# A change to a kernel

A Trainium2 kernel in Tile. Each change is traced through the code before it is run; then its result is given, and at the end why.

## The inputs

From the reference program:

~~~python
D_MODEL = 1024
BATCH = 1
SEQ = 512
DEPTH = 1
D_MIX = D_MODEL
ATTN_WIDTH = D_MIX // 2
HEAD_DIM = 64
N_HEADS = ATTN_WIDTH // HEAD_DIM
CONV_WIDTH = D_MIX - ATTN_WIDTH
CONV_GROUPS = CONV_WIDTH // HEAD_DIM
CONV_K = 31
D_IN = 3 * ATTN_WIDTH + N_HEADS + 2 * CONV_WIDTH
D_FF = int(math.ceil((8 * D_MODEL / 3) / 256) * 256)
Q_BLOCK = 128
N_MOD = 6
EPS = 1e-6
DEPTH_2 = 2
N_A_LAYERS = DEPTH_2 // 2
N_B_LAYERS = DEPTH_2 - N_A_LAYERS
M_EXPAND = 2
M_D_INNER = M_EXPAND * D_MODEL
M_HEADDIM = 64
M_HEADS = M_D_INNER // M_HEADDIM
M_GROUPS = 4
M_D_STATE = 128
M_D_CONV = 4
M_CHUNK = 128
M_CONV_DIM = M_D_INNER + 2 * M_GROUPS * M_D_STATE
M_IN_DIM = 2 * M_D_INNER + 2 * M_GROUPS * M_D_STATE + M_HEADS
SB_HEAD_DIM = 64
SB_HEADS = D_MODEL // SB_HEAD_DIM
SB_WIDTH = SB_HEADS * SB_HEAD_DIM
SB_BLOCK = 128
_drawn_inputs = setup_inputs
def setup_inputs(seed=0):
    out = dict(first_inputs(seed))
    for name, value in second_inputs(seed + 1).items():
        if name != "x":
            out[name + "_2"] = value
    return out
def setup_inputs(seed=0):
    import zlib
    import numpy as np
    out = dict(_drawn_inputs(seed))
    spreads = {}
    factors = {'conv_b': 8.0,
     'conv_ln_g': 3.706,
     'conv_ln_b': 8.0,
     'mix_pre_g': 2.847,
     'mix_post_g': 3.576,
     'ffn_pre_g': 2.721,
     'ffn_post_g': 4.053,
     'ada_b': 3.491,
     'ada_b_2': 4.789,
     'norm_g_2': 2.669,
     'm_conv_b_2': 8.0,
     'm_d_2': 11.914,
     'm_norm_g_2': 4.145,
     'kv_ada_b_2': 8.0,
     'kv_norm_g_2': 8.0}
    for name, (base, spread) in spreads.items():
        noise = np.random.default_rng([zlib.crc32(name.encode()), seed]).standard_normal(out[name].shape)
        drawn = base * np.exp(spread * noise) if base else spread * noise
        out[name] = __import__('jax').numpy.asarray(drawn.astype(out[name].dtype))
    for name, factor in factors.items():
        out[name] = (out[name] * factor).astype(out[name].dtype)
    return out
~~~

## The kernel

This version passes the check below. Parts that the changes do not touch are left out, as marked.

~~~python
from contextlib import ExitStack, nullcontext
from itertools import zip_longest
import concourse.bass as bass
import concourse.tile as tile
from concourse import mybir
from concourse._compat import with_exitstack
F32 = mybir.dt.float32
F32R = mybir.dt.float32r
I32 = mybir.dt.int32
BF16 = mybir.dt.bfloat16
AF = mybir.ActivationFunctionType
ALU = mybir.AluOpType
AX = mybir.AxisListType
P = 128
S = 512
D = 1024
NT = S // P
KD = D // P
# ... lines 19 to 23 left out
LAG = 2
# ... lines 25 to 48 left out
    def __init__(self, w, k0, nk, c0, nc, big=False, whole=False):
        self.src = w[k0 * P : (k0 + nk) * P, c0 : c0 + nc].rearrange("(k p) c -> p k c", p=P)
        self.nk, self.nc, self.big, self.whole = nk, nc, big, whole
# ... lines 52 to 56 left out
class Out:
    def __init__(self, b, w, ktiles, acts, big=()):
# ... lines 59 to 70 left out
    def steps(self, ts, ks, ahead=0):
        def step(t, hf, i):
            b = self.b
            if t not in self.pss:
                self.pss[t] = [b.psum("pa" if t < 2 else "ps") for _ in range(2)]
            while self.nsplit <= i:
                with b.prio("osplit"):
                    self.split(self.nsplit)
            wh, wl = b.take(self.units[i])
            if self.nsplit <= min(ks[-1] + ahead, self.n - 1):
                with b.prio("osplit"):
                    self.split(self.nsplit)
            sp, j = self.sp[i // 2], i % 2
            tb, cs = slice(t * P, (t + 1) * P), slice(hf * 512, hf * 512 + 512)
            b.mm3(self.pss[t][hf], sp[:, j, tb], sp[:, 2 + j, tb], wh[:, 0, cs], wl[:, 0, cs], i == 0, i == self.n - 1)
            if t == NT - 1 and hf == 1:
                b.drop(self.units[i])
        for t in ts:
            self.next[t] = ks[-1] + 1
        return [lambda t=t, hf=hf, i=i: step(t, hf, i) for t in ts for hf in (0, 1) for i in ks]
    def last(self, t):
        return self.steps([t], range(self.next[t], self.n))
    def rest(self, i0):
        steps = []
# ... lines 95 to 97 left out
class Body:
# ... lines 99 to 105 left out
        self.bp = pool("bp", 2)
# ... lines 107 to 110 left out
        self.ps = pool("ps", 4, space=bass.MemoryType.PSUM)
# ... lines 112 to 125 left out
    def wait(self, i, prev):
        self.tc.add_manual_dep(i, prev.name, mybir.DependencyInfo(
            mybir.DependencyClass.Sync, mybir.DependencyReason.DATA), reason="wait")
# ... lines 129 to 135 left out
    def behind(self, n, m):
        ins = self.instructions()
# ... lines 138 to 141 left out
    def run(self, *lists):
        order = [((i + 0.5) / len(l), n, f) for n, l in enumerate(lists) for i, f in enumerate(l)]
        for _, _, f in sorted(order, key=lambda o: o[:2]):
            f()
            self.pump()
# ... lines 147 to 149 left out
    def at(self, name, steps):
        def f(step):
            with self.prio(name):
                step()
        return [lambda step=step: f(step) for step in steps]
# ... lines 155 to 162 left out
    def nm(self, s):
        self.uid += 1
        return f"{s}_{self.uid}"
    def psum(self, tag="ps"):
        return self.ps.tile([P, 512], F32, tag=tag, name=self.nm(tag))
    def w512(self, dt=F32):
        return self.wk.tile([P, 512], dt, tag="w512", name=self.nm("w"))
    def big(self, dt=F32):
        return self.lp.tile([P, 4, 512], dt, tag="big", name=self.nm("b"))
    def small(self, n=1):
        t = self.sm.tile([P, 8], F32, tag="sm", name=self.nm("sm"))
        return t[:, 0:n]
    def add(self, u):
        self.plan.append(u)
# ... lines 177 to 181 left out
    def load(self, upto=None):
        while self.nload < (len(self.plan) if upto is None else upto) and self.nraw < NRAW:
            u = self.plan[self.nload]
            t = self.rawp.tile([P, 1024], F32, tag="raw", name=self.nm("raw"))
# ... lines 186 to 188 left out
            u.at = self.clock
            self.nload += 1
            self.nraw += 1
    def split(self, u):
# ... lines 193 to 195 left out
        if u.whole:
            w = self.whip.tile([P, 1024], F32, tag="whi", name=self.nm("whi"))
            self.ring += 1
            nc.scalar.copy(w[:, :n], u.raw)
            u.parts = r(w), None
            return
        if u.big:
            b = self.big(F32R).rearrange("p a b -> p (a b)")
            hi, lo = b[:, 0:1024], b[:, 1024:2048]
        else:
            hi = self.whip.tile([P, 1024], F32R, tag="whi", name=self.nm("whi"))
            lo = self.wlop.tile([P, 1024], F32R, tag="wlo", name=self.nm("wlo"))
            self.ring += 1
        nc.scalar.copy(hi[:, :n], u.raw)
# ... lines 210 to 214 left out
    def advance(self):
# ... lines 216 to 218 left out
        if isinstance(u, Unit) and not u.big and self.ring == NRING:
# ... lines 220 to 232 left out
    def pump(self):
# ... lines 234 to 241 left out
        if self.nsplit < len(self.plan):
            u = self.plan[self.nsplit]
            if self.clock >= u.at + DMA_STEPS[isinstance(u, Sums)] and self.advance():
                self.load()
    def after(self, n, f):
        self.delayed.append([n, f])
# ... lines 248 to 254 left out
    def drop(self, *us):
        self.ring -= sum(not u.big for u in us)
    def mm3(self, ps, lh, ll, rh, rl, first, last):
        mm = self.nc.tensor.matmul
        mm(ps, lhsT=lh, rhs=rh, start=first, stop=False)
        mm(ps, lhsT=lh, rhs=rl, start=False, stop=False)
        mm(ps, lhsT=ll, rhs=rh, start=False, stop=last)
    def proj_f(self, w, c0, ncol, act, evac):
        steps = []
        for u0 in range(0, ncol, 256):
            un = min(256, ncol - u0)
            kk = 4 if un > 128 else KD
            units = [self.add(Unit(w, k0, kk, c0 + u0, un)) for k0 in range(0, KD, kk)]
            for j0 in range(0, un, P):
                box = []
                def step(k, j0=j0, m=min(P, un - j0), kk=kk, un=un, u0=u0, units=units, box=box):
                    if k == 0:
                        box.append(self.psum("pa"))
                    wh, wl = self.take(units[k // kk])
                    a = act()
                    self.mm3(box[0][:m, :], wh[:, k % kk, j0 : j0 + m], wl[:, k % kk, j0 : j0 + m],
                             a[0][k // 4][:, k % 4, :], a[1][k // 4][:, k % 4, :], k == 0, k == KD - 1)
                    if j0 + m == un and k % kk == kk - 1:
                        self.drop(units[k // kk])
                    if k == KD - 1:
                        with self.prio("evac"):
                            evac((u0 + j0) // P, box[0])
                steps += [lambda k=k, f=step: f(k) for k in range(KD)]
        return steps
    def proj_32(self, w, c0, act, bias, evac):
        nc = self.nc
        u = self.add(Unit(w, 0, KD, c0, 32, whole=True))
        box = []
        def step(k0):
            if k0 == 0:
                box.append(self.psum("pa"))
            w, _ = self.take(u)
            a = act()
            for j in range(2):
                for k in range(k0, k0 + 4):
                    o = 32 * (k - k0)
                    nc.tensor.matmul(box[0][o : o + 32, :], lhsT=w[:, k, :], rhs=a[j][k // 4][:, k % 4, :].bitcast(F32),
                                     start=k0 + j == 0, stop=k0 + j == 5)
            if k0 == 4:
                self.drop(u)
# ... lines 300 to 306 left out
        return [lambda: step(0), lambda: step(4)], out
    def proj_t(self, w, c0, act, evac, first=False):
        units = [self.add(Unit(w, k0, 2, c0, 512, big=first and k0 < 4)) for k0 in range(0, KD, 2)]
        pss = {}
        def step(t, k):
            if k == 0:
                pss[t] = self.psum("pa")
            a = act()
            wh, wl = self.take(units[k // 2])
            tb = slice(t * P, (t + 1) * P)
            self.mm3(pss[t], a[0][k // 4][:, k % 4, tb], a[1][k // 4][:, k % 4, tb], wh[:, k % 2, :], wl[:, k % 2, :],
                     k == 0, k == KD - 1)
            if t == NT - 1 and k % 2 == 1:
                self.drop(units[k // 2])
            if k == KD - 1:
                if first:
                    self.late.append(lambda: evac(t, pss[t]))
                else:
                    with self.prio("evac_t"):
                        evac(t, pss[t])
        if first:
            return [[lambda t=t, k=k: step(t, k) for k in range(KD)] for t in range(NT)]
        return [lambda t=t, k=k + i: step(t, k) for k in range(0, KD, 2) for t in range(NT) for i in (0, 1)]
    def consts(self):
# ... lines 331 to 334 left out
        nc.gpsimd.affine_select(out=self.ident, in_=self.ident, pattern=[[-1, P]], base=0, channel_multiplier=1,
                                compare_op=ALU.is_equal, fill=0.0)
        self.identb = t([P, P], BF16, "identb")
        nc.vector.tensor_copy(self.identb, self.ident)
        self.own = t([P, S], BF16, "own")
        nc.vector.memset(self.own[:, : S - P], 0.0)
        nc.vector.tensor_copy(self.own[:, S - P :], self.ident)
# ... lines 342 to 346 left out
        nc.gpsimd.affine_select(out=mf, in_=zf, pattern=[[-1, P]], base=0, channel_multiplier=1,
                                compare_op=ALU.is_ge, fill=NEG)
# ... lines 349 to 351 left out
        nc.gpsimd.affine_select(out=self.U, in_=self.ones, pattern=[[1, P]], base=0, channel_multiplier=-1,
                                compare_op=ALU.is_ge, fill=0.0)
        self.E4 = t([P, 32], F32, "E4")
        nc.gpsimd.memset(self.E4, 1.0)
        for b in range(0, P, 32):
            nc.gpsimd.affine_select(out=self.E4[b : b + 32, :], in_=self.E4[b : b + 32, :], pattern=[[-1, 32]], base=0,
                                    channel_multiplier=1, compare_op=ALU.is_equal, fill=0.0)
# ... lines 359 to 361 left out
        for b in (0, 32):
            nc.gpsimd.affine_select(out=e[b : b + 32, :], in_=e[b : b + 32, :], pattern=[[-1, 32]], base=0,
                                    channel_multiplier=1, compare_op=ALU.is_equal, fill=0.0)
# ... lines 365 to 375 left out
        def f(ps=None):
# ... lines 377 to 380 left out
    def bcast_row(self, row):
        t = self.bp.tile([P, D], F32, tag="bc", name=self.nm("bc"))
# ... lines 383 to 389 left out
    def ada_sums(self, w, c0, c, fin):
        nc = self.nc
        box = {}
        def step(k):
            def f(raw):
                if k == 0:
                    self.summing = True
                    box["a"] = self.bp.tile([P, D], F32, tag="bc", name=self.nm("acc"))
                acc, ck = box["a"], c[:, k : k + 1]
                if k == 0:
                    nc.vector.tensor_scalar(acc, raw, ck, None, ALU.mult)
                else:
                    nc.vector.scalar_tensor_tensor(acc, raw, ck, acc, ALU.mult, ALU.add)
                if k == KD - 1:
                    self.after(16, lambda: fin(acc))
            return f
        return [Sums(w, k, c0, step(k)) for k in range(KD)]
    def ada_cols(self, w, c0, c, bias, gain, name):
        nc = self.nc
        def fin(acc):
            ps = self.psum()
            with self.prio("colsum"):
                for j in range(KD):
                    self.colsum(ps[:, j : j + 1], [acc[:, j * P : (j + 1) * P]])
            g = self.cp.tile([P, KD], F32, name=name, tag=name)
            b = self.v[bias]
            if gain is None:
                nc.vector.tensor_tensor(g, ps[:, :KD], b, ALU.add)
            else:
                nc.vector.scalar_tensor_tensor(g, ps[:, :KD], 1.0, b, ALU.add, ALU.add)
# ... lines 420 to 422 left out
        return self.ada_sums(w, c0, c, fin)
    def ada_row(self, w, c0, brow, grow, c, name):
        nc = self.nc
        def fin(acc):
# ... lines 427 to 435 left out
            def row():
# ... lines 437 to 441 left out
                nc.scalar.copy(s, ps)
# ... lines 443 to 445 left out
                self.after(24, done)
            def done():
                if grow is not None:
                    nc.gpsimd.tensor_tensor(G, acc, G, ALU.mult)
                self.mods[name] = acc if grow is None else G
                self.summing = False
            self.after(8, bias)
            self.after(16, row)
        return self.ada_sums(w, c0, c, fin)
    def squares(self, src, scale, dst):
        junk = self.junkp.tile([P, 512], BF16, tag="junk", name=self.nm("junk"))
# ... lines 457 to 468 left out
    def rsqrt(self, m, new):
        nc = self.nc
        i, y, u, mh = new(), new(), new(), new()
        steps = [
# ... lines 473 to 476 left out
        steps += 3 * [
# ... lines 478 to 481 left out
        return y, steps
    def as_row(self, c):
        ps = self.psum()
# ... lines 485 to 488 left out
    def new_h(self):
        return [[self.big(F32R) for _ in range(2)] for _ in range(2)]
    def block(self, t, pss, gate, norm, mod=None, h=None, keep=None):
# ... lines 492 to 495 left out
        ys, ss, rs, xn, pt = [], [], {}, [], []
        def a():
            for hf in range(2):
                if norm:
                    ss.append(self.small())
                    self.squares(pss()[hf], 1.0 / 32.0, ss[hf])
                ys.append(self.w512())
                nc.vector.tensor_tensor(ys[hf], pss()[hf], gate()[:, hs[hf]], ALU.mult)
        def b():
            rs[0] = self.small()
            return self.rstd2(*ss, rs[0]) if norm else []
        def c():
# ... lines 508 to 514 left out
            ss[:] = s2
        def d(y=None):
            rs[1] = self.small() if y is None else y
            return self.rstd2(*ss, rs[1])
        def e():
            for i in range(2):
                xn.append(self.w512())
# ... lines 522 to 525 left out
        def r():
            for i in range(2):
# ... lines 528 to 530 left out
                pt.append(ps.rearrange("p (k c) -> p k c", k=4))
        def f():
            G, Sh = (self.mods[n] for n in mod)
            y = [v.rearrange("p (k c) -> p k c", k=4) for v in xn]
            for k in range(4):
# ... lines 536 to 541 left out
                if k == 3:
                    for i in range(2):
                        hi, lo = h()[0][i][:, :, tb], h()[1][i][:, :, tb]
                        nc.scalar.copy(hi, y[i])
                        nc.gpsimd.tensor_tensor(lo, y[i], hi.bitcast(F32), ALU.subtract)
            if keep is not None:
                for i in range(2):
                    (nc.scalar.copy, nc.vector.tensor_copy)[i](keep()[i][:, :, tb], pt[i])
        return dict(a=a, b=b, c=c, d=d, e=e, r=r, f=f)
    def boundary(self, out, gate, norm, mod, h, first, keep=None):
        nc = self.nc
        st = [self.block(t, lambda t=t: out.pss[t], gate, norm, mod, h, keep) for t in range(NT)]
        nc.scalar.activation(self.small(), self.ones[:, 0:1], AF.Sqrt, scale=0.0)
        for s in BOUNDARY.split():
            kind, t = s[0], int(s[1])
            with self.prio("b" + kind):
                if kind == "m":
                    self.run(out.last(t))
                elif kind == "p":
                    self.run(first[t])
                elif kind == "n":
                    self.side(st[t]["d"]() if t >= 0 else [], st[t + 1]["b"]() if t + 1 < NT else [])
                elif kind == "b":
                    self.side(st[t]["b"]())
                elif kind == "d":
                    self.side(st[t]["d"]())
                elif kind == "l":
# ... lines 569 to 587 left out
    def stack(self, hi, lo, src, r, scale=None):
        nc = self.nc
        if scale is None:
            nc.scalar.copy(hi, src[r : r + 64, :])
# ... lines 592 to 598 left out
    def stack_k(self, ks, kx, src, e):
        h, l = slice(64 * e, 64 * e + 64), slice(64 - 64 * e, 128 - 64 * e)
        self.stack(ks[h, e, :], ks[l, e, :], src, 64 * e)
        for a, b in ((h, l), (l, h)):
            self.nc.sync.dma_start(kx[a, e, :].bitcast(F32), ks[b, e, :].bitcast(F32))
    def qk(self, ps, qs, ks, kx, t, mask, extra=None):
        nc = self.nc
        N = (t + 1) * P
        tb = slice(t * P, N)
        nc.tensor.matmul(ps[:, :N], lhsT=qs[:, tb], rhs=ks[:, :N], start=True, stop=False)
        if mask is not None:
            nc.tensor.matmul(ps[:, tb], lhsT=self.identb, rhs=mask, start=False, stop=False)
        if extra is not None:
            nc.tensor.matmul(ps[:, :N], lhsT=extra[0], rhs=extra[1][:, :N], start=False, stop=False)
        nc.tensor.matmul(ps[:, :N], lhsT=qs[:, tb], rhs=kx[:, :N], start=False, stop=True)
    def probs(self):
        a, b, c, d, e = (self.w512() for _ in range(5))
        return [[a[:, 384:512], c[:, 0:256], a[:, 0:384], d], [b[:, 384:512], c[:, 256:512], b[:, 0:384], e]]
    def pv(self, Ps, v, c0, done, tag="pa"):
        nc = self.nc
        box, pts, copies = {}, {}, {}
        def trans(s, e):
            N = S - s * P
# ... lines 622 to 648 stand in the diff
        act = lambda: self.h
        h = self.h = self.new_h()
        got = {}
        keep = lambda n: lambda j, ps: got.__setitem__(n, ps)
        cu = []
        for k in range(KD):
            cu.append(self.add(Unit(w, k, 1, 1544 + P, 7 * P)))
        c3 = self.proj_f(w, 1544, P, act, keep("val"))
        self.sums = (self.ada_cols(A["ada_w"][0], 4 * D, self.c1, "bG2", "gG2", "G2")
                     + self.ada_cols(A["ada_w"][0], 3 * D, self.c1, "bS2", None, "S2")
                     + self.ada_row(A["ada_w"][0], 2 * D, A["ada_b"][:, 2 * D : 3 * D], A["mix_post_g"], self.c1, "g1"))
        v = []
        pv = self.proj_t(w, 1024, act, lambda t, ps: nc.scalar.copy(v[0][:, t, :], ps))
        lf = []
        def ef(ps):
            f = self.w512()[:, :32]
            f4 = f.rearrange("p (c n) -> p c n", c=NT)
            nc.vector.tensor_reduce(f4, ps[:, :, 0:8, :], AX.X, ALU.add)
            L = self.log1p_exp(f, 32)
            nc.vector.scalar_tensor_tensor(f, f, 0.0, L, ALU.min, ALU.subtract)
            lf.append(f)
        pf, f1 = self.proj_32(w, 1536, act, lambda: self.b_f, ef)
        X, Y, Q = [], [], []
        for i in range(4):
            def eq(j, ps):
                X.append(self.big(F32R))
                if not Y:
                    Y.append(self.big(F32R))
                for e in (0, 1):
                    self.stack_q(X[-1][:, e, :], ps, e)
            def ek(j, ps, i=i):
                for e in (0, 1):
                    self.stack_k(X[-1][:, 2:4, :], Y[0][:, 2 * (i % 2) : 2 * (i % 2) + 2, :], ps, e)
            self.rate = RATE[i]
            Q.append((self.proj_f(w, i * P, P, act, eq), self.proj_f(w, 512 + i * P, P, act, ek)))
        self.rate = 1
        y, at = [], []
        out = Out(self, A["w_o"][0], [4, 5, 6, 7, 0, 1, 2, 3],
                  lambda k: at[0][:, k, :] if k < 4 else y[0][:, k - 4, :], big=range(4))
        assert not self.sums
        yield
        def sigmoid(gate):
            sg = self.w512()
            nc.scalar.activation(sg, gate, AF.Sigmoid)
            return sg
        ud = [self.dram.tile([P, S + 4], F32, name=f"u{ct}", tag=f"u{ct}") for ct in range(4)]
        taps = []
        def conv(ct, val, sg):
# ... lines 697 to 699 left out
            u4 = self.big()
            loads = [nc.sync.dma_start(u4[32 * s : 32 * s + 32, :, :],
                                       ud[ct][:, 1 + s : 1 + s + S].rearrange("(g c) x -> c g x", g=4))
                     for s in range(4)]
            def products():
                ps = self.psum()
                with self.prio("conv_mm"):
                    for m in range(8):
                        for g in range(4):
                            i = nc.tensor.matmul(ps[32 * g : 32 * g + 32, 4 * m :], lhsT=taps[ct // 2][:, ct % 2, 7 - m, g, :],
                                                 rhs=u4[:, g, : S - 4 * m], start=m == 0, stop=m == 7)
                            if m == g == 0:
                                for l in loads:
                                    self.wait(i.ins, l.ins)
                nc.scalar.activation(yc[:, ct, :], ps, AF.Identity, bias=self.v_conv_b[:, ct : ct + 1])
            return products
        def diagonals():
            w4 = self.conv_w.rearrange("p (m t g) -> p m t g", m=8, t=4)
            for i in range(2):
                taps.append(self.big().rearrange("p a b -> p (a b)").rearrange("p (t m g c) -> p t m g c", t=2, m=8, g=4))
# ... lines 720 to 727 left out
        for k in range(KD):
            wh, wl = self.take(cu[k])
            self.drop(cu[k])
            if k == KD - 1:
                yc = self.big()
                y.append(yc)
            self.advance()
            self.load()
            if k == 1:
                self.ada_raw(KD - 1)
            hk, lk = h[0][k // 4][:, k % 4, :], h[1][k // 4][:, k % 4, :]
            prods = [(j, a, b) for a, b in ((wh, hk), (wl, hk), (wh, lk)) for j in (0, 4, 1, 5, 2, 6, 3)]
            if k + 2 < KD:
                self.first_sums(k + 2, 0)
            for i, (j, a, b) in enumerate(prods):
                if i == AHEAD and k + 1 < KD:
# ... lines 744 to 746 left out
                    if k + 2 < KD:
                        self.first_v(k + 2)
                        self.first_sums(k + 2, 1)
                nc.tensor.matmul(acc[j], lhsT=a[:, 0, j * P : j * P + P], rhs=b, start=k == 0 and i < 7,
                                 stop=k == KD - 1 and i >= 14)
                if k == KD - 1 and i >= 14 and j in (3, 4, 5, 6):
                    sg = sigmoid(acc[j])
                    if j > 3:
                        tp.append(conv(j - 3, acc[j - 4], sg))
            if k == KD - 2:
# ... lines 757 to 765 left out
        tp.append(conv(0, got["val"], sg))
        self.stage = "fox"
        v.append(self.big())
# ... lines 769 to 781 left out
                                           ALU.mult, ALU.subtract)
        self.run(Q[0][0][:4])
        self.urgent(f1)
        self.run(Q[0][0][4:] + Q[0][1][:4], tp[3:])
        self.urgent(f2)
        self.run(Q[0][1][4:])
        at.append(self.big())
        pr = {}
        def scores(i):
            pr[i] = Ps, rs, ri = self.probs(), self.small(8), self.small(8)
            def step(t, e):
                N = (t + 1) * P
                hh = 2 * i + e
                ps = self.psum()
                self.qk(ps, X[i][:, e, :], X[i][:, 2 + e, :], Y[0][:, 2 * (i % 2) + e, :], t, self.mask_le,
                        (self.E[:, hh : hh + 1].to_broadcast([P, P]), hl))
                nm = self.small()
# ... lines 799 to 807 stand in the diff
                for t in range(NT):
                    for e in (0, 1):
                        nc.tensor.matmul(row[64 * e : 64 * e + 64, t * P : (t + 1) * P], rhs=self.ident,
                                         lhsT=pr[i][2][:, 2 * t + e : 2 * t + e + 1].to_broadcast([P, 64]),
                                         start=True, stop=True)
                R = self.w512()
                nc.scalar.copy(R, row)
                nc.vector.tensor_tensor(at[0][:, i, :], ps, R, ALU.mult)
            return self.pv(lambda: pr[i][0], v[0], i * P, done, tag)
        main = [q for i in range(1, 4) for q in Q[i]]
        box = {}
        def mean():
            s = [self.w512(), self.w512()]
            nc.gpsimd.tensor_tensor(s[0], yc[:, 0, :], yc[:, 1, :], ALU.add)
            nc.vector.tensor_tensor(s[1], yc[:, 2, :], yc[:, 3, :], ALU.add)
            nc.gpsimd.tensor_tensor(s[0], s[0], s[1], ALU.add)
# ... lines 824 to 834 left out
        def factor():
# ... lines 836 to 840 left out
            r, steps = self.rsqrt(m, lambda: self.small(4))
            self.side(steps)
            box["r"] = self.w512()
            nc.scalar.copy(box["r"], self.as_row(r))
# ... lines 845 to 851 left out
        for i in range(3):
            self.run(main[2 * i], self.at("attend", attend(i - 1)) if i else self.at("ln", ln[:6]))
            self.run(main[2 * i + 1], self.at("scores", scores(i)) + idle, self.at("ln", ln[6:]) if i == 0 else [])
        self.run(out.steps((0, 1), (0, 1)), self.at("attend_last", attend(2, "ps")))
        self.run(out.steps((0, 1), (2, 3)), self.at("scores_last", scores(3)) + idle)
        self.run(out.steps((0, 1), (4, 5)), self.at("attend_last", attend(3, "ps")))
        self.run(out.steps((2, 3), range(4)))
        self.h = self.new_h()
        self.boundary(out, lambda: self.mods["g1"], True, ("G2", "S2"), act, self.first["ffn"])
    def ffn(self):
        nc, A = self.nc, self.A
        w = A["w_ffn_in"][0]
        a2, kw = A["ada_w_2"], A["kv_ada_w_2"]
        F = 2816
        g, gt, box = [], {}, {}
# ... lines 867 to 870 left out
        def eut(t, ps):
# ... lines 872 to 875 left out
            nc.scalar.copy(g[0][:, :, t * P : (t + 1) * P], pt.rearrange("p (j c) -> p j c", j=4))
        self.first["ffn"] = self.proj_t(w, 0, act, egt, first=True)
        self.sums = (self.ada_row(A["ada_w"][0], 5 * D, A["ada_b"][:, 5 * D : 6 * D], A["ffn_post_g"], self.c1, "g2")
                     + self.ada_cols(a2[0], D, self.c2, "bGm", "gGm", "Gm")
                     + self.ada_cols(a2[0], 0, self.c2, "bSm", None, "Sm")
                     + self.ada_cols(kw, D, self.c2, "bGk", "gGk", "Gk")
                     + self.ada_cols(kw, 0, self.c2, "bSk", None, "Sk"))
        ut = self.proj_t(w, F, act, eut)
        main = []
        for u0 in range(512, F, 256):
# ... lines 886 to 889 left out
            def eu(j, ps, gs=gs, u0=u0):
                i = u0 // P + j
                if i // 4 == len(g):
                    g.append(self.big())
                nc.vector.tensor_tensor(g[i // 4][:, i % 4, :], ps, gs[j], ALU.mult)
            main += self.proj_f(w, u0, 256, act, eg) + self.proj_f(w, F + u0, 256, act, eu)
# ... lines 896 to 899 left out
        g.append(self.big())
# ... lines 901 to 904 left out
        self.boundary(out, lambda: self.mods["g2"], True, ("Gm", "Sm"), act, self.first["mamba"])
    def mamba(self):
# ... lines 907 to 913 left out
        def ez(g):
            def f(t, ps):
                if t == 0:
                    z[g] = self.big()
                nc.scalar.activation(z[g][:, t, :], ps, AF.Silu)
            return f
        def conv(idx, dst):
            def f(j, ps):
# ... lines 922 to 924 left out
                for d in (1, 2, 3):
                    m = (3 - d) * 24 + i
                    nc.vector.scalar_tensor_tensor(cv[:, d:], ps[:, : S - d], mw()[:, m : m + 1], cv[:, d:],
# ... lines 928 to 930 left out
        def dst(g):
            def f(j):
                if j == 0:
                    xsT[g] = self.big()
                return xsT[g][:, j, :]
            return f
        def pxbc(g):
            return (self.proj_f(w, 4096 + g * P, P, act, conv(16 + g, lambda j: BC[0][:, 2 * (g % 2), :]))
                    + self.proj_f(w, 4608 + g * P, P, act, conv(20 + g, lambda j: BC[0][:, 2 * (g % 2) + 1, :]))
                    + self.proj_f(w, 2048 + g * 512, 512, act, conv(4 * g, dst(g))))
        self.first["mamba"] = self.proj_t(w, 0, act, ez(0), first=True)
        QT = []
        def edt(ps):
            qt = self.w512().rearrange("p (n k) -> p n k", n=4)
            QT.append(qt)
            dt = self.w512()[:, :P]
            nc.vector.tensor_reduce(dt.rearrange("p (c n) -> p c n", c=NT), ps, AX.X, ALU.add)
# ... lines 948 to 952 left out
        self.sums = (self.ada_row(a2[0], 2 * D, A["ada_b_2"][0:1, 2 * D :], None, self.c2, "gm")
                     + self.ada_cols(a2[1], D, self.c2, "bGs", "gGs", "Gs")
                     + self.ada_cols(a2[1], 0, self.c2, "bSs", None, "Ss"))
        main = [pxbc(0)]
        for g in range(1, 4):
            main.append((self.proj_t(w, (g - 1) * 512, act, ez(g - 1)) if g > 1 else []) + pxbc(g))
        main.append(self.proj_t(w, 3 * 512, act, ez(3)))
# ... lines 960 to 963 left out
        BC.append(self.big())
        self.run(pdt)
        cum = self.w512()[:32, :]
        cumd = self.dram.tile([1, 32 * S], F32, name="cumd", tag="cumd")
# ... lines 968 to 983 left out
        def dt3():
# ... lines 985 to 987 left out
            nc.scalar.copy(cum, ps[:32, :])
# ... lines 989 to 998 left out
        def ssd(g):
# ... lines 1000 to 1004 left out
            def scores():
                ps = self.psum()
                for cs in cs_:
                    nc.tensor.matmul(ps[:, cs], lhsT=B()[:, cs], rhs=C()[:, cs], start=True, stop=True)
                box["sc"] = self.w512()
                nc.scalar.copy(box["sc"], ps)
            def parts(a, hi, lo):
                nc.scalar.copy(hi, a)
                nc.gpsimd.tensor_tensor(lo, a, hi.bitcast(F32), ALU.subtract)
            def bt():
# ... lines 1015 to 1017 left out
                box["CB"] = t = self.big(F32R)
                nc.scalar.copy(t[:, 0, :384], ps[:, :384])
# ... lines 1020 to 1023 left out
            def rows(i):
                box["M", i] = self.big()
                nc.sync.dma_start(box["M", i].rearrange("p a b -> p (a b)"),
                                  cumd[0:1, (2 * g + i) * 4 * S : (2 * g + i + 1) * 4 * S].partition_broadcast(P))
            def decay(i):
# ... lines 1029 to 1031 left out
                nc.gpsimd.affine_select(out=m4, in_=m4, pattern=[[0, NT], [1, P]], base=0, channel_multiplier=-1,
                                        compare_op=ALU.is_ge, fill=-NEG)
# ... lines 1034 to 1037 left out
            def xs(c):
                if c == 0:
                    box["y"] = self.big()
# ... lines 1041 to 1052 left out
            def diag(c):
                py = self.psum()
                with self.prio("diag_mm"):
                    for i in range(8):
                        for t in (0, 64):
# ... lines 1058 to 1060 left out
                            if i == t == 0 and c == 0:
                                self.wait(m.ins, box["decayed"].ins)
                nc.vector.tensor_tensor(box["y"][:, c, :], py, box["xD", c], ALU.add)
            def off(c):
                po = self.psum()
                t = box["CB"]
                self.mm3(po, t[:, 2, cs_[c]], t[:, 3, cs_[c]], *box["sp", c - 1], True, True)
                yo = self.w512()
                nc.vector.tensor_tensor(r3(yo), r3(po), q(2, c), ALU.mult)
                y = box["y"][:, c, :]
                nc.gpsimd.tensor_tensor(y, y, yo, ALU.add)
            def state(c):
# ... lines 1073 to 1077 left out
                if c == 0:
                    nc.scalar.copy(new, pu)
# ... lines 1080 to 1084 left out
            def gate(c):
                if c == 0:
                    box["ss"] = self.small(4)
                y = box["y"][:, c, :]
                nc.vector.tensor_tensor(y, y, z[g][:, c, :], ALU.mult)
                self.squares(y, 512.0 ** -0.5, box["ss"][:, c : c + 1])
            def factor():
                m = self.small(4)
                nc.vector.tensor_scalar(m, box["ss"], EPS, None, ALU.add)
                box["r"], steps = self.rsqrt(m, lambda: self.small(4))
                self.side(steps)
                yT.append(self.big())
# ... lines 1097 to 1099 left out
            def trans(c):
                y = box["y"][:, c, :]
                ps = self.psum()
                for j in range(4):
                    nc.tensor.transpose(ps[:, j * P : (j + 1) * P], y[:, j * P : (j + 1) * P], self.ident)
                nc.scalar.copy(yT[g][:, :, cs_[c]], ps.rearrange("p (j c) -> p j c", j=4))
            L = lambda f, *a: self.at(f.__name__, [lambda: f(*a)])[0]
            s = [L(rows, 0), L(rows, 1), L(scores), L(bt), L(xs, 0)] + [L(decay, i) for i in range(8)]
            s.insert(-2, L(state, 0))
# ... lines 1109 to 1115 left out
                    s += [L(state, c)]
            e = [L(gate, c) for c in range(NT)] + [L(factor), L(norm, 0)]
            for c in range(NT):
                e += ([L(norm, c + 1)] if c + 1 < NT else []) + [L(trans, c)]
            return s, e
        for g in range(3):
            s, e = ssd(g)
            self.run(main[g + 1], s + e)
        s, e = ssd(3)
        self.run(main[4], s)
        self.run(out.steps((0, 1), range(4)), e)
        self.run(out.steps((2, 3), range(4), 2))
        self.run(out.rest(4))
        self.h = self.new_h()
        self.xnT = [self.big(), self.big()]
        self.boundary(out, lambda: self.mods["gm"], False, ("Gk", "Sk"), act, self.first["sb"], lambda: self.xnT)
    def sb(self):
# ... lines 1133 to 1169 stand in the diff
                    h4[i][k // 4] = self.big(F32R)
            g, s = self.mods["Gs"][:, k : k + 1], self.mods["Ss"][:, k : k + 1]
            y = self.w512()
            nc.scalar.activation(y, self.xnT[k // 4][:, k % 4, :], AF.Identity, scale=g, bias=s)
# ... lines 1174 to 1189 stand in the diff
                nc.vector.tensor_tensor_scan(R[:, 0:N][:, ::-1], R[:, 0:N][:, ::-1], self.own[:, S - N : S][:, ::-1], 0.0,
# ... lines 1191 to 1218 stand in the diff
        def end(t):
            st = self.block(t, lambda: out.pss[t], lambda: gate, False)
            st["a"]()
            st["c"]()
            r = self.small()
            for f in st["d"](r):
                f()
            o = [self.w512(), self.w512()]
            hs = [slice(0, 512), slice(512, 1024)]
            nc.gpsimd.tensor_tensor(o[0], self.x[:, t, hs[0]], fg[:, hs[0]], ALU.mult)
            nc.scalar.mul(o[0], o[0], r)
            nc.vector.scalar_tensor_tensor(o[1], self.x[:, t, hs[1]], r, fg[:, hs[1]], ALU.mult, ALU.mult)
            for i in range(2):
                nc.sync.dma_start(self.out[0, t * P : (t + 1) * P, hs[i]], o[i])
        self.run(out.steps((0,), (6, 7)))
        end(0)
        self.run(out.steps((1,), (6, 7)))
        end(1)
        self.run(out.steps((2,), range(8)))
        end(2)
        self.run(out.steps((3,), range(8)))
        end(3)
    def startup(self):
# ... lines 1242 to 1246 left out
        nc.scalar.dma_start(st[8:24, 0:P], rows(ab[:, 0 : 2 * D]))
# ... lines 1248 to 1257 left out
        def ada_raw(k):
            v = raws[k] = self.big().rearrange("p a (k c) -> p (a k) c", c=256)
            for b in (0, 1):
                nc.sync.dma_start(v[:, :, b * P : (b + 1) * P],
                                  aw[:, b * D + k * P : b * D + k * P + P].rearrange("(k p) c -> p k c", p=P))
        raws, accs = {}, {}
        for k in range(KD - 1):
# ... lines 1265 to 1282 left out
        ps = self.psum()
# ... lines 1284 to 1290 left out
        xT = [self.big(), self.big()]
        ss = [self.small(4), self.small(4)]
        for t in range(NT):
# ... lines 1294 to 1297 left out
            self.squares(self.x[:, t, 0:512], 1.0 / 32.0, ss[0][:, t : t + 1])
            nc.vector.scalar_tensor_tensor(self.w512(), self.x[:, t, 512:1024], 1.0 / 1024.0, self.x[:, t, 512:1024],
                                           ALU.mult, ALU.mult, accum_out=ss[1][:, t : t + 1])
            if t == NT - 1:
                r = self.first_rstd(*ss)
            for i in range(2):
# ... lines 1304 to 1307 left out
                (nc.vector.tensor_copy, nc.scalar.copy)[i](xT[i][:, :, t * P : (t + 1) * P],
# ... lines 1309 to 1311 left out
        def first_sum(b):
            for k in range(KD):
                for j in range(0, P, 32):
                    nc.tensor.matmul(sums[j : j + 32, b : b + 1], lhsT=raws[0][:, k, b * P + j : b * P + j + 32],
                                     rhs=self.c1[:, k : k + 1], start=k == 0, stop=k == KD - 1)
# ... lines 1317 to 1320 left out
        nc.scalar.copy(R, Rp)
# ... lines 1322 to 1342 left out
        vs = {}
        def first_v(k):
            vs[k] = self.w512()
            nc.vector.tensor_tensor(vs[k], xT[k // 4][:, k % 4, :], R, ALU.mult)
        def first_cols(k, between=None):
# ... lines 1348 to 1351 left out
            v, y = vs[k], self.w512()
# ... lines 1353 to 1373 left out
        nc.vector.scalar_tensor_tensor(r, u, 1.5, q, ALU.subtract, ALU.mult, reverse0=True)
        return r
    def vectors(self):
# ... lines 1377 to 1382 left out
        bg, f2 = self.rows_to_cols([rows(ab[:, 3 * D : 5 * D]), rows(A["ffn_pre_g"]), rows(b2[0:1, 0 : 2 * D]),
                                    rows(A["norm_g_2"]), rows(b2[1:2, 0 : 2 * D]), rows(kb),
# ... lines 1385 to 1394 left out
        def step():
            for f in (f0, f1, f2):
                f()
            nc.scalar.activation(self.c2, cr[:, 32:40], AF.Silu)
        return step
    def build(self):
        cp = self.cp
        self.x = cp.tile([P, NT, D], F32, name="x", tag="x")
        self.c1 = cp.tile([P, KD], F32, name="c1", tag="c1")
        self.c2 = cp.tile([P, KD], F32, name="c2", tag="c2")
        self.v, self.first = {}, {}
# ... lines 1406 to 1419 left out
_OUT = (1, S, D)
# ... lines 1421 to 1435 left out
~~~

## The check

Each version is built for the chip and then run in the instruction-level simulator with its race detector on. The run must end, and the outputs must be finite and agree with the reference within bounds. A version can fail by a data race, a semaphore race, a deadlock, NaN or inf, wrong values, a read of memory that it has not written, or a refusal by the build. The simulator fills memory that was never written with NaN and refuses most reads of bytes that still belong to an earlier tile. Tile gives a tile its slot at its first write; tiles of one tag take their slots in the order in which the code first writes them, while other ready work may be reordered; a deadlock over slots is found when the kernel is built.

## Change 1, to the kernel above

~~~diff
--- before.py
+++ after.py
@@ -622,27 +622,34 @@
             ps = self.psum()
             for t in range(s, NT):
                 nc.tensor.transpose(ps[:, (t - s) * P : (t - s + 1) * P], Ps()[e][t][:, s * P : (s + 1) * P], self.ident)
-            if s < 2:
-                pts[s, e] = self.w512()[:, :N]
-            elif e == 0:
-                two = self.w512()
-                pts[s, 0], pts[s, 1] = two[:, :N], two[:, N : 2 * N]
+            if s == 3:
+                w = self.w512()
+                pts[3, e], pts[1, e] = w[:, :P], w[:, P:]
+            elif s == 0:
+                pts[s, e] = self.w512()
+            elif s == 2 and e == 0:
+                w = self.w512()
+                pts[2, 0], pts[2, 1] = w[:, :N], w[:, N:]
             copies[s, e] = (nc.scalar.copy, nc.vector.tensor_copy)[e](pts[s, e], ps[:, :N])
         def mms(*ss):
-            if 0 in ss:
+            if 2 in ss:
                 box["po"] = self.psum(tag)
+            first = True
             with self.prio("pv"):
                 for s in ss:
-                    for e in (0, 1):
-                        c = c0 + 64 * e
-                        m = nc.tensor.matmul(box["po"][64 * e : 64 * e + 64, s * P :], lhsT=v[:, s, c : c + 64],
-                                             rhs=pts[s, e], start=s == 0, stop=s == NT - 1)
-                        if s == ss[0] and e == 0:
-                            for k in ((s, 1), (ss[1], 0), (ss[1], 1)):
-                                self.wait(m.ins, copies[k].ins)
-        steps = [lambda s=s, e=e: trans(s, e) for s in range(NT) for e in (0, 1)]
-        steps.insert(4 + LAG, lambda: mms(0, 1))
-        return steps + [lambda: None] * LAG + [lambda: mms(2, 3), lambda: done(box["po"])]
+                    for a, b in ((0, 256), (256, S)) if s == 0 else ((s * P, S),):
+                        for e in (0, 1):
+                            c = c0 + 64 * e
+                            m = nc.tensor.matmul(box["po"][64 * e : 64 * e + 64, a:b], lhsT=v[:, s, c : c + 64],
+                                                 rhs=pts[s, e][:, a - s * P : b - s * P], start=(s, a) in ((2, 256), (0, 0)),
+                                                 stop=(s, b) in ((1, S),))
+                            if first:
+                                first = False
+                                for k in ((s, 1), (ss[1], 0), (ss[1], 1)):
+                                    self.wait(m.ins, copies[k].ins)
+        steps = [lambda s=s, e=e: trans(s, e) for s in (3, 2, 1, 0) for e in (0, 1)]
+        steps.insert(4 + LAG, lambda: mms(2, 3))
+        return steps + [lambda: None] * LAG + [lambda: mms(0, 1), lambda: done(box["po"])]
     def fox(self):
         nc, A = self.nc, self.A
         w = A["w_in"][0]
@@ -799,9 +806,9 @@
                 nc.vector.reduce_max(nm, ps[:, :N], AX.X, negate=True)
                 nc.scalar.activation(Ps[e][t], ps[:, :N], AF.Exp, bias=nm,
                                      accum_out=rs[:, 2 * t + e : 2 * t + e + 1])
-                if t == NT - 1 and e == 1:
+                if t == 0 and e == 1:
                     nc.vector.reciprocal(ri, rs)
-            return [lambda t=t, e=e: step(t, e) for t in range(NT) for e in (0, 1)]
+            return [lambda t=t, e=e: step(t, e) for t in (3, 2, 1, 0) for e in (0, 1)]
         def attend(i, tag="pa"):
             def done(ps):
                 row = self.psum()
@@ -1133,37 +1140,42 @@
         nc, A = self.nc, self.A
         kw, qw = A["kv_w_2"], A["sb_in_w_2"][0]
         act = lambda: self.h
-        vs, ks, ots, X, Y, zt = [], [], [], [], [], {}
+        vs, ots, X, Y, zt = [], [], [], [], {}
+        h4 = [[None, None], [None, None]]
         def ev(hf):
             def f(t, ps):
                 if t == 0:
                     vs.append(self.big())
                 nc.scalar.copy(vs[hf][:, t, :], ps)
             return f
-        def ek(j, ps):
-            if j % 4 == 0:
-                ks.append(self.big())
-            nc.scalar.copy(ks[j // 4][:, j % 4, :], ps)
         self.first["sb"] = self.proj_t(kw, 1024, act, ev(0), first=True)
         self.sums = self.ada_row(A["ada_w_2"][1], 2 * D, A["ada_b_2"][1:2, 2 * D :], None, self.c2, "gs")
         pv1 = self.proj_t(kw, 1024 + 512, act, ev(1))
-        pk = self.proj_f(kw, 0, D, act, ek)
-        Q = []
-        for i in range(8):
+        def ez(i, ps):
+            zt[i] = self.w512()
+            nc.scalar.activation(zt[i], ps, AF.Sigmoid)
+            nc.vector.tensor_tensor(zt[i], ps, zt[i], ALU.mult)
+        fill = []
+        for i in range(9):
             def eq(j, ps, i=i):
+                X.append(self.big(F32R))
                 for e in (0, 1):
                     self.stack_q(X[i][:, e, :], ps, e)
-            def ez(j, ps, i=i):
-                zt[i] = self.w512()
-                nc.scalar.activation(zt[i], ps, AF.Sigmoid)
-                nc.vector.tensor_tensor(zt[i], ps, zt[i], ALU.mult)
-            Q.append((self.proj_f(qw, i * P, P, act, eq), self.proj_f(qw, D + i * P, P, act, ez)))
+            def ek(j, ps, i=i):
+                if not Y:
+                    Y.append(self.bp.tile([P, D], F32R, tag="bc", name=self.nm("kx")).rearrange("p (a b) -> p a b", a=2))
+                for e in (0, 1):
+                    self.stack_k(X[i][:, 2:4, :], Y[0], ps, e)
+            f = self.proj_f(qw, i * P, P, lambda: h4, eq) if i < 8 else []
+            if i > 0:
+                f += self.proj_f(qw, D + (i - 1) * P, P, lambda: h4, lambda j, ps, i=i: ez(i - 1, ps))
+            if i < 8:
+                f += self.proj_f(kw, i * P, P, act, ek)
+            fill.append(f)
         out = Out(self, A["sb_out_w_2"][0], list(range(8)), lambda k: ots[k // 4][:, k % 4, :], big=(4, 5, 6, 7))
         assert not self.sums
         yield
         self.stage = "sb"
-        self.run(pv1)
-        h4 = [[None, None], [None, None]]
         def mod(k):
             if k % 4 == 0:
                 for i in (0, 1):
@@ -1174,16 +1186,15 @@
             hi, lo = h4[0][k // 4][:, k % 4, :], h4[1][k // 4][:, k % 4, :]
             nc.vector.tensor_copy(hi, y)
             (nc.vector, nc.gpsimd)[k % 2].tensor_tensor(lo, y, hi.bitcast(F32), ALU.subtract)
-        self.run(pk[:32])
-        self.run(pk[32:], self.at("mod", [lambda k=k: mod(k) for k in range(KD)]))
-        self.h = h4
+        self.run(pv1, self.at("mod", [lambda k=k: mod(k) for k in range(KD)]))
+        self.run(fill[0])
         pr = {}
         def scores(i):
             Ps = pr[i] = self.probs()
             def step(t, e):
                 N = (t + 1) * P
                 ps = self.psum()
-                self.qk(ps, X[i][:, e, :], X[i][:, 2 + e, :], Y[0][:, 2 * (i % 2) + e, :], t, None)
+                self.qk(ps, X[i][:, e, :], X[i][:, 2 + e, :], Y[0][:, e, :], t, None)
                 pr_, R = Ps[e][t], self.w512()
                 nc.scalar.activation(R[:, :N], ps[:, :N], AF.Sigmoid, scale=-1.0)
                 nc.scalar.activation(pr_, ps[:, :N], AF.Sigmoid)
@@ -1191,28 +1202,19 @@
                                              ALU.mult, ALU.max)
                 nc.gpsimd.tensor_tensor(pr_[:, : N - 1], pr_[:, : N - 1], R[:, 1:N], ALU.mult)
                 nc.gpsimd.memset(pr_[:, N - 1 : N], 0.0)
-            return [lambda t=t, e=e: step(t, e) for t in range(NT) for e in (0, 1)]
+            return [lambda t=t, e=e: step(t, e) for t in (3, 2, 1, 0) for e in (0, 1)]
         def attend(i, tag="pa"):
             def done(ps):
                 if i % 4 == 0:
                     ots.append(self.big())
                 nc.vector.tensor_tensor(ots[i // 4][:, i % 4, :], ps, zt[i], ALU.mult)
             return self.pv(lambda: pr[i], vs[i // 4], i % 4 * P, done, tag)
-        def keys(i):
-            def step(e):
-                if e == 0:
-                    X.append(self.big(F32R))
-                    if not Y:
-                        Y.append(self.big(F32R))
-                self.stack_k(X[i][:, 2:4, :], Y[0][:, 2 * (i % 2) : 2 * (i % 2) + 2, :], ks[i // 4][:, i % 4, :], e)
-            return [lambda: step(0), lambda: step(1)]
-        self.run(Q[0][0] + Q[0][1], keys(0))
-        for i in range(7):
-            self.run(Q[i + 1][0], self.at("sb_attend", attend(i - 1)) if i else [], self.at("keys", keys(i + 1)))
-            self.run(Q[i + 1][1], self.at("sb_scores", scores(i)))
-        self.run(out.steps((0, 1), (0, 1)), self.at("attend_last", attend(6)))
-        self.run(out.steps((0, 1), (2, 3)), self.at("scores_last", scores(7)))
-        self.run(out.steps((0, 1), (4, 5)), self.at("attend_last", attend(7, "ps")))
+        for i in range(8):
+            f = fill[i + 1] if i < 7 else fill[8] + out.steps((0, 1), range(4))
+            n = 12 if i < 7 else 10
+            self.run(f[:n], self.at("sb_attend", attend(i - 1)) if i else [])
+            self.run(f[n:], self.at("sb_scores", scores(i)))
+        self.run(out.steps((0, 1), (4, 5)), self.at("attend_last", attend(7)))
         gate = self.mods["gs"]
         fg = self.bcast_row(A["final_g_2"].unsqueeze(0))
         nc.scalar.activation(self.small(), self.ones[:, 0:1], AF.Sqrt, scale=0.0)
~~~

### Trace

1. The hunks, in order:
   - `pv`: transposes now run s = 3, 2, 1, 0; `pts` is re-packed into `w512` tiles; `mms(2, 3)` runs before `mms(0, 1)`; the s = 0 product is split at column 256; the start and stop flags change. It touches tag `w512` and the `box["po"]` bank. `fox` and `sb` both use it.
   - `fox` scores: t runs 3 to 0, and the reciprocal moves to t = 0, e = 1.
   - `sb` setup: `ks` and `pk` go, `h4` moves up, and `fill` holds nine lists of q, z and k projections. `Y[0]` becomes one [P, D] F32R tile of pool `bp`, tag `bc`.
   - `sb` run: `pv1` runs with `mod`, then `fill[0]`.
   - `sb` scores: `Y[0][:, e, :]` and reversed t.
   - `sb` main loop: `keys` goes; `out.steps((0, 1), range(4))` joins the last trip; `attend(7)` loses its `"ps"` tag.

2. Packing in `pv`. For s = 3, each e takes one tile: `pts[3, e], pts[1, e] = w[:, :P], w[:, P:]`, 128 and 384 columns. N is 512 - 3·128 = 128 and 512 - 128 = 384, so both match. For s = 2, one tile gives two 256-column halves. For s = 0, each e has a whole tile. That is five `w512` tiles against six before. When s = 1 is reached, `pts[1, e]` already exists, so every `copies[s, e]` has a destination of the right width.

3. Call order. The list is (3,0), (3,1), (2,0), (2,1), (1,0), (1,1), and index 4 + LAG = 6 receives `mms(2, 3)`. All four copies that it waits on are written by then. `mms(0, 1)` follows all eight transposes and two empty steps, which covers (0,e) and (1,e). `box["po"]` is created under `if 2 in ss`, the first call. No name is read before it exists.

4. Start flags in `mms`. In the first call, s = 2 writes 256:512 with start true, then s = 3 adds at 384:512. In the second call, s = 0, a = 0 writes 0:256 with start true, because (0, 0) is in the tuple. Does that disturb 256:512? The Trainium skill's PSUM page states that a matmul with `first_mm` clears the written bits of the whole 2 KiB bank on the quadrants it writes, whatever bytes of it are written. `po` is one [P, 512] F32 bank, and half e occupies the same two quadrants in both calls.

   The next piece, a = 256, start false, therefore finds clear bits and overwrites. The s = 2 and s = 3 sums in 256:512 are lost for both e; s = 1 then adds to what s = 0 left. Query rows 256 to 511 lose the keys of blocks 2 and 3, in `fox` and in `sb`. On a chip that is a finite wrong result on every schedule.

5. `fox` scores reversed. `rs` columns 2t + e for t = 3..1 are written before t = 0, and `if t == 0 and e == 1` is the last step, so `reciprocal(ri, rs)` sees eight written columns. The `probs` slices do not depend on the order: a, c and d hold t = 0 and 2, 1, and 3 for e = 0. This place is sound.

6. `sb` key buffer. Can `ek` for i + 1 overwrite `Y[0]` before `scores(i)` is issued? For i = 0 to 6, `fill[i + 1]` places q in steps 0-7, z in 8-15 and k in 16-23 (for i = 0 to 6 all three exist). With n = 12, the second run holds 12 steps beside 8 scores. The last k step sits at 11.5/12 = 0.958 and the last score at 7.5/8 = 0.9375, so the evacuation that writes `Y[0]` follows the last score in code. Tile orders the write after those reads. The tile is viewed as [P, 2, 512], and `Y[0][:, e, :]` fits.

7. Pool `bp` has two `bc` slots. The `gs` accumulator stays live as `gate`, and `Y[0]` takes the other slot once `gm` is dead after the mamba boundary. `fg` comes from `bcast_row` after `scores(7)`, the last reader of `Y[0]`. No cycle arises there from the printed lines.

8. `zt`: `ez(i - 1)` lies in `fill[i]`, run in trip i - 1, while `attend(i - 1)` runs in trip i. `zt[7]` comes from `fill[8]` in trip 7, before `attend(7)`. `X[i]` is appended by `eq` before `ek` of the same i. `h4` is filled by `mod` beside `pv1`, before `fill[0]`.

9. PSUM slots in the tail. `self.ps = pool("ps", 4, space=bass.MemoryType.PSUM)` gives each of the tags `pa` and `ps` four slots; each tile is 512 F32 = one bank, and 4 + 4 = 8 banks fill PSUM. `Out.steps` takes `[b.psum("pa" if t < 2 else "ps") for _ in range(2)]`.

   In trip 7, `f` is 8 steps of `ez(7)` and 16 of `out.steps((0, 1), range(4))`. The first run has 10 of them: the z box, then two steps with t = 0. `attend(6)` starts its `po` at 6.5/13 = 0.5 and the first out step is at 8.5/10 = 0.85, so that `po` gets its slot earlier and is later freed by `done`. In the second run the other 14 steps write `pss[0][1]`, `pss[1][0]` and `pss[1][1]`. After it, four `pa` tiles are open with only k = 0..3 of 8 accumulated.

10. Then `self.run(out.steps((0, 1), (4, 5)), self.at("attend_last", attend(7)))` runs. The removed line passed `"ps"`; now the default is `tag="pa"`, so `po` of `attend(7)` is a fifth `pa` tile. Which slot can it get? `pss[0]` is last read by `st["a"]()` in `end(0)`, after `out.steps((0,), (6, 7))`. The matmul of i = 7 needs the split of `ots[1][:, 3, :]`, which `done` of `attend(7)` writes from that same `po`.

    `pss[1]` is read later still, by `end(1)`. So `po` waits for a release that needs `po`. Since a tile gets its slot at its first write and all four holders were first written in trip 7, reordering other ready work does not help. `fox` keeps `attend(3, "ps")` in the same position, so its tail escapes.

11. Weighing: step 4 is a certain fault, but only once the kernel runs. Step 10 is a certain cycle over the `pa` slots, and slot cycles are found at build time, hence it is met first. The forecast is a deadlock at the first write of `po` in `attend(7)`, with the fault of step 4 standing behind it.

Verdict before the run: it deadlocks (chance of passing: 2 in 100).

### Result

The version deadlocked.

~~~text
DeadlockException: Deadlock detected!
Tile pa_2148_11676 (needed by I-11677, InstMatmult from kernel.py::643) is waiting for a slot of tag 'pa' of pool 'ps' (bufs=4); all of that tag's slots are held by pa_2108_11477, pa_2109_11478, pa_2128_11570, pa_2129_11571.
If the tiles on a line above must be live at the same time, raise bufs= for their tag or give some of them another tag.
  line 1434, in kernel: with tile.TileContext(nc) as tc:
~~~

## Trying a fix

Step 10: I-11677 is the first write of attend(7)'s `po`, pa_2148_11676; the holders 2108, 2109, 2128 and 2129 are `pss[0]` and `pss[1]`. The `"ps"` tag must return. Step 4's loss also needs mending: only (2, 256) may start the bank.

~~~diff
--- before.py
+++ after.py
@@ -642,5 +642,5 @@
                             c = c0 + 64 * e
                             m = nc.tensor.matmul(box["po"][64 * e : 64 * e + 64, a:b], lhsT=v[:, s, c : c + 64],
-                                                 rhs=pts[s, e][:, a - s * P : b - s * P], start=(s, a) in ((2, 256), (0, 0)),
+                                                 rhs=pts[s, e][:, a - s * P : b - s * P], start=(s, a) == (2, 256),
                                                  stop=(s, b) in ((1, S),))
                             if first:
@@ -1215,5 +1215,5 @@
             self.run(f[:n], self.at("sb_attend", attend(i - 1)) if i else [])
             self.run(f[n:], self.at("sb_scores", scores(i)))
-        self.run(out.steps((0, 1), (4, 5)), self.at("attend_last", attend(7)))
+        self.run(out.steps((0, 1), (4, 5)), self.at("attend_last", attend(7, "ps")))
         gate = self.mods["gs"]
         fg = self.bcast_row(A["final_g_2"].unsqueeze(0))
~~~

`po` of `attend(7)` now takes one of four `ps` slots, with output rows 2 and 3 not yet begun. The start at (2, 256) clears the bits of the whole bank for each e, so the piece 0:256 overwrites and 256:512 keeps its sums. The split at 256 keeps those two cases apart. The remaining risk is a later slot or value fault, perhaps around `Y[0]` in the two `bc` slots; it weighs less than the two cures. Chance of passing: 85 in 100.

The patched version passed the check.

The run confirms both edits together; the patched version was not run on a chip. It cures the slot cycle and takes back only the tag, keeping the packing, the reversed order and the split at 256. No run had the slot cured and the start flag unchanged, so the wrong sums of step 4 rest on the bank rule and not on a run. `po` of `attend(7)` now shares the four `ps` slots with its own transposes.

## Why change 1 failed

The rule, from the message and the code, is that a fifth live tile of a four-slot tag cannot get a slot when none of the four can be released first. Before the change the explicit `"ps"` in the `attend(7)` call kept `po` out of that tag.

The second rule is the PSUM page's, cited in step 4: a start clears the bits of the whole bank on the quadrants written, so only the first product into each half may carry it. The old order was safe because the only start of each half came with s = 0, its first product.

On a chip. The build stops while the instructions are being ordered, so no program exists and nothing reaches a chip.

The trace in hindsight. The forecast was right. Step 10 decided it, and the four holders in the message confirm step 9's slot count.

Step 9, "the other 14 steps write `pss[0][1]`, `pss[1][0]` and `pss[1][1]`", leaves out that the first two of them still write `pss[0][0]`, for k = 2 and 3. Step 4, "lose the keys of blocks 2 and 3", overstates: columns 256 to 383 lose block 2 alone, since s = 3 writes 384:512.

Step 4's lost sums were not run in this version; the patched version does not have that fault, because `start=(s, a) == (2, 256)` sets the flag once per half. Step 7's slot use and step 10's split rest partly on left-out lines.

To carry over. When a change drops or alters a tile's tag argument, count the tiles of the tag it now falls into that are open at its first write, and ask whether any of them can be released without that new tile. When it reorders the products of one bank, check that no later start falls on a quadrant of that bank in which a partial sum still has products to come.
